# A change to a kernel

A Trainium2 kernel in Tile. Each change is traced through the code before it is run; then its result is given, and at the end why.

## The inputs

From the reference program:

~~~python
D_MODEL = 1024
BATCH = 1
SEQ = 1024
DEPTH = 1
DEC_BATCH = 8
DEC_SEQ = 1
PAST_LEN = 2048
PAGE_SIZE = 128
HEAD_DIM = 64
HEADS_PER_GROUP = 4
ATTN_GROUPS = ((128, 1), (512, 4), (2048, 16))
N_ATTN_GROUPS = len(ATTN_GROUPS)
ATTN_WIDTH = N_ATTN_GROUPS * HEADS_PER_GROUP * HEAD_DIM
ATTN_OUT_WIDTH = HEADS_PER_GROUP * HEAD_DIM
SSM_CH_PER_GROUP = 16
SSM_STATE = 64
SSM_WIDTH = D_MODEL // 2
SSM_GROUPS = SSM_WIDTH // SSM_CH_PER_GROUP
D_FF = 2816
DT_MIN = 0.01
DT_MAX = 0.1
RMS_EPS = 1e-6
Q_BLOCK = 128
COL_Q = SSM_WIDTH
COL_K = COL_Q + ATTN_WIDTH
COL_V = COL_K + ATTN_WIDTH
COL_GATE_SSM = COL_V + ATTN_WIDTH
COL_GATE_ATTN = COL_GATE_SSM + D_MODEL
IN_WIDTH = COL_GATE_ATTN + D_MODEL
kernel_name = "gated_s5_dilated_attn_macaron_step"
~~~

The reference program's inputs, by name, type and shape:

~~~text
x_prompt: float32 [1, 1024, 1024]
x_sample: float32 [8, 1, 1024]
cache_kv_w128: float32 [1, 8, 128, 2, 4, 64]
cache_kv_w512: float32 [1, 8, 512, 2, 4, 64]
cache_kv_w2048: float32 [1, 8, 2048, 2, 4, 64]
state_ssm_re: float32 [1, 8, 32, 64]
state_ssm_im: float32 [1, 8, 32, 64]
g_ffn1: float32 [1, 1024]
w1_gate: float32 [1, 1024, 2816]
w1_up: float32 [1, 1024, 2816]
w1_down: float32 [1, 2816, 1024]
g_mix: float32 [1, 1024]
w_in: float32 [1, 1024, 4864]
g_q: float32 [1, 3, 64]
g_k: float32 [1, 3, 64]
ssm_a_re: float32 [1, 32, 64]
ssm_a_im: float32 [1, 32, 64]
ssm_log_dt: float32 [1, 32]
ssm_b_re: float32 [1, 32, 64, 16]
ssm_b_im: float32 [1, 32, 64, 16]
ssm_c_re: float32 [1, 32, 16, 64]
ssm_c_im: float32 [1, 32, 16, 64]
ssm_d: float32 [1, 512]
w_glu: float32 [1, 512, 512]
b_glu: float32 [1, 512]
w_ssm_proj: float32 [1, 512, 1024]
w_attn_proj: float32 [1, 256, 1024]
w_o: float32 [1, 1024, 1024]
g_ffn2: float32 [1, 1024]
w2_gate: float32 [1, 1024, 2816]
w2_up: float32 [1, 1024, 2816]
w2_down: float32 [1, 2816, 1024]
~~~

## The kernel

This version passes the check below. Parts that the changes do not touch are left out, as marked.

~~~python
import math
from contextlib import ExitStack
import numpy as np
import concourse.bass as bass
import concourse.tile as tile
from concourse import mybir
F32 = mybir.dt.float32
F32R = mybir.dt.float32r
I32 = mybir.dt.int32
AF = mybir.ActivationFunctionType
ALU = mybir.AluOpType
PSUM = bass.MemoryType.PSUM
D = 1024
KT = 8
NT = 1032
CH = 344
# ... lines 17 to 22 stand in the diff
LN2 = math.log(2.0)
RC = (0.9999999722595986, -0.5000001942512718, 0.3752462980896746, -0.31223542387747644)
WIN = (128, 512, 2048)
DIL = (1, 4, 16)
GB = (1, 1, 1, 1, 1, 1, 1, 0)
# ... lines 28 to 32 left out
XB = 5
# ... lines 34 to 41 left out
INS = ['x_prompt', 'x_sample', 'cache_kv_w128', 'cache_kv_w512', 'cache_kv_w2048', 'state_ssm_re', 'state_ssm_im',
       'g_ffn1', 'w1_gate', 'w1_up', 'w1_down', 'g_mix', 'w_in', 'g_q', 'g_k', 'ssm_a_re', 'ssm_a_im', 'ssm_log_dt',
       'ssm_b_re', 'ssm_b_im', 'ssm_c_re', 'ssm_c_im', 'ssm_d', 'w_glu', 'b_glu', 'w_ssm_proj', 'w_attn_proj', 'w_o',
       'g_ffn2', 'w2_gate', 'w2_up', 'w2_down']
# ... lines 46 to 50 left out
class Step:
# ... lines 52 to 54 left out
    def consts(s):
# ... lines 56 to 58 left out
        s.ident = s.cst.tile([128, 128], F32, name="ident")
        nc.vector.tensor_scalar(s.ident, ip, 0.0, None, op0=ALU.is_equal)
        s.ones = s.cst.tile([128, 128], F32, name="ones")
# ... lines 62 to 70 left out
        s.gains = s.cst.tile([128, 3, KT], F32, name="gains")
        for z, nm in enumerate(('g_ffn1', 'g_mix', 'g_ffn2')):
            nc.gpsimd.dma_start(s.gains[:, z], s.i[nm].rearrange("o (k p) -> p (o k)", p=128))
        s.gqk = s.cst.tile([128, 2, 3], F32, name="gqk")
        for z, nm in enumerate(('g_q', 'g_k')):
# ... lines 76 to 80 left out
    def rsq(s, pool, p, scale, n=CH):
        nc = s.nc
        v, r0, t, e = (pool.tile([128, CH], F32, name=f"rs{z}", bufs=1)[:, :n] if n == CH else
                       pool.tile([128, n], F32, name=f"rn{z}", bufs=2) for z in range(4))
        nc.scalar.activation(v, p, AF.Identity, scale=scale, bias=s.eps)
        nc.scalar.activation(r0, v.bitcast(I32), AF.Exp, scale=-0.5 * LN2 / 8388608.0, bias=s.seed)
        nc.scalar.activation(t, r0, AF.Square)
        nc.vector.tensor_mul(v, v, t)
        nc.vector.tensor_scalar(e, v, 1.0, None, op0=ALU.subtract)
        nc.vector.tensor_scalar(t, e, RC[3], RC[2], op0=ALU.mult, op1=ALU.add)
        nc.vector.tensor_mul(t, t, e)
        nc.vector.scalar_tensor_tensor(t, t, RC[1], e, op0=ALU.add, op1=ALU.mult)
        nc.vector.scalar_tensor_tensor(e, t, RC[0], r0, op0=ALU.add, op1=ALU.mult)
        return e
    def norm(s, pool, c, z, xT, ah, al):
        nc = s.nc
        ss = pool.tile([128, CH], F32, name="ss", bufs=1)
        for k in range(KT):
            if k == 0:
                nc.scalar.activation(ss, xT[c][:, k], AF.Square)
            else:
                sq = pool.tile([128, CH], F32, name="sq", bufs=2)
                nc.scalar.activation(sq, xT[c][:, k], AF.Square)
                (nc.gpsimd if k <= PN[z] else nc.vector).tensor_add(ss, ss, sq)
        p = s.pt.tile([128, 512], F32, name="pT")
        nc.tensor.matmul(p[:, :CH], s.ones, ss, start=True, stop=True)
        s.scaled(pool, c, z, xT, ah, al, s.rsq(pool, p[:, :CH], 1.0 / D))
# ... lines 108 to 114 left out
    def loadw(s, src, k=KT, d=0):
        nc = s.nc
        raw = s.wp.tile([128, KT, 128], F32, name="raw", bufs=2)
        dst = raw[:, :k]
        nc.sync.dma_start(dst.rearrange("p (d k) q -> p d (k q)", d=d) if d else dst, src)
        s.shift()
        h = s.wp.tile([128, KT, 128], F32R, name="wh", bufs=4)
        l = s.wp.tile([128, KT, 128], F32R, name="wl", bufs=4)
        with s.tc.high_priority(offset=WP):
            nc.scalar.copy(h[:, :k], raw[:, :k])
            nc.vector.tensor_sub(l[:, :k], raw[:, :k], h[:, :k])
        return h, l
    def colw(s, w, c0, k=KT):
        return s.loadw(w[0].rearrange("(k p) f -> p k f", p=128)[:, :, c0:c0 + 128], k)
    def mm3(s, p, W, A, kts, first=True, last=True):
# ... lines 130 to 137 left out
    def dense(s, W, c, kts=None, A=None):
        p = s.pm.tile([128, 512], F32, name="pm")
        s.mm3(p[:, :CH], W, A or (s.ah[c], s.al[c]), kts or [(k, k) for k in range(KT)])
        return p[:, :CH]
    def new_act(s):
        s.ah = [s.act.tile([128, KT, CH], F32R, name=f"ah{c}") for c in range(NCH)]
        s.al = [s.act.tile([128, KT, CH], F32R, name=f"al{c}") for c in range(NCH)]
    def ffn(s, hp, tmp, wg, wu, wd, xT, after, fill=None, lg=4):
        nc = s.nc
        H = {}
        def gateup(f):
            Wg, Wu = s.pre or (s.colw(wg, 128 * f), s.colw(wu, 128 * f))
            s.pre = None
            hh = hp.tile([128, NCH, CH], F32R, name="hh")
            hl = hp.tile([128, NCH, CH], F32R, name="hl")
            for c in range(NCH):
                pg, pu = s.dense(Wg, c), s.dense(Wu, c)
                h = tmp.tile([128, CH], F32, name="h")
                nc.scalar.activation(h, pg, AF.Silu)
                nc.vector.tensor_mul(h, h, pu)
                nc.scalar.copy(hh[:, c], h)
                nc.vector.tensor_sub(hl[:, c], h, hh[:, c])
            H[f] = hh, hl
        def down(fs):
            W = [s.loadw(wd[0][128 * f:128 * f + 128, :].rearrange("p (m q) -> p m q", q=128)) for f in fs]
            last = fs[-1] == NF - 1
            if last:
                order = [(m, c) for c in range(NCH) for m in range(KT)]
            else:
                order = [(m, c) for m in range(KT) for c in range(NCH)]
            for m, c in order:
                p = s.pm.tile([128, 512], F32, name="pm")[:, :CH]
                for i, f in enumerate(fs):
                    s.mm3(p, W[i], H[f], [(m, c)], i == 0, i == len(fs) - 1)
                nc.vector.scalar_tensor_tensor(xT[c][:, m], p, 0.5, xT[c][:, m], op0=ALU.mult, op1=ALU.add)
                if last:
                    after(c, m)
        for f in range(0, NF, 2):
            gateup(f)
            gateup(f + 1)
            if f and f < NF - 2:
                down((f - 2, f - 1))
            if fill:
                fill(f // 2)
        if lg < 4:
            down(range(NF - 4, NF - lg))
        down(range(NF - lg, NF))
    def pexp(s, out, x, t):
        V = s.nc.vector
# ... lines 187 to 189 left out
        V.tensor_scalar(k, k, MAGIC, None, op0=ALU.subtract)
# ... lines 191 to 195 left out
        V.tensor_scalar(ki, k, 127.0, 8388608.0, op0=ALU.add, op1=ALU.mult)
        V.scalar_tensor_tensor(out, p, 1.0, ki.bitcast(F32), op0=ALU.add, op1=ALU.mult)
    def ssm_pools(s, pp, tp):
        def t(sh, dt=F32, pool=None):
# ... lines 200 to 209 left out
        V = nc.vector
        t, _ = s.ssm_pools(tp, tp)
# ... lines 212 to 216 left out
        pa = s.pt.tile([128, 512], F32, name="pT")
        for h in range(2):
            nc.tensor.transpose(pa[:, 32 * h:32 * h + 32], a2[:, h], s.ident[:32, :32])
        are, aim = t([128, 32]), t([128, 32])
# ... lines 221 to 230 left out
        V.tensor_scalar(k, k, MAGIC, None, op0=ALU.subtract)
        c1, c2 = 6.28125, float(np.float32(1.9350051879882812e-3))
# ... lines 233 to 235 left out
        sn, cs = t([128, 32]), t([128, 32])
# ... lines 237 to 294 left out
        V = nc.vector
# ... lines 296 to 311 left out
            pc = s.pt.tile([128, 512], F32, name="pT")
# ... lines 313 to 330 left out
            pc = s.pt.tile([128, 512], F32, name="pT")
# ... lines 332 to 347 left out
    def ssm_tables(s, tp, tmp, n):
        nc = s.nc
        V, P = nc.vector, nc.gpsimd
# ... lines 351 to 360 left out
            return tmp.tile([128, CH], F32, name=nm, bufs=2 if nm in ("sq", "xn") else 1)[:, :sh]
        for g0 in (4 * n - 4, 4 * n - 2):
# ... lines 363 to 368 left out
            L = 1
# ... lines 370 to 401 left out
            pb = s.pt.tile([128, 2, 2, 128], F32, name="pT")
# ... lines 403 to 422 left out
        V, P = nc.vector, nc.gpsimd
        g0 = 4 * bt
        sl = slice(g0, g0 + 4)
        def T(nm, sh, bufs=2):
# ... lines 427 to 435 left out
        U = T("U", [128, 4, 144])
# ... lines 437 to 441 left out
        w, VT, w2 = T("w", [128, 4, 128], 1), T("VT", [128, 4, 128], 1), T("w2", [128, 4, 128], 1)
# ... lines 443 to 445 left out
            pv = s.pt.tile([128, 2, 144], F32, name="pT")
# ... lines 447 to 461 left out
        S = T("S", [128, 4, 137])
# ... lines 463 to 468 left out
        Y = T("Y", [128, 4, 136])
        for h in range(2):
            py = s.pt.tile([128, 2, 136], F32, name="pT")
# ... lines 472 to 499 left out
        p = s.pt.tile([128, 512], F32, name="pT")
# ... lines 501 to 505 left out
        p = s.pt.tile([128, 512], F32, name="pT")
# ... lines 507 to 515 left out
        V = nc.vector
        ip, ev = tp.tile([128, 256], I32, name="aip"), tp.tile([128, 128], I32, name="aev")
# ... lines 518 to 521 left out
        V.tensor_scalar(s.m12, f, 0.0, NEG, op0=ALU.is_lt, op1=ALU.mult)
        V.tensor_scalar(f, f, 128.0, NEG, op0=ALU.is_gt, op1=ALU.mult)
# ... lines 524 to 526 left out
        V.tensor_scalar(s.m3, s.m3, NEG, None, op0=ALU.mult)
# ... lines 528 to 535 left out
        two = (b > 0) if g == 0 else (b % 2 == 1) if g == 1 else False
# ... lines 537 to 543 left out
            p = s.pt.tile([128, 4, 128], F32, name="pT")
# ... lines 545 to 565 left out
            p = s.pt.tile([128, 4, 128], F32, name="pT")
# ... lines 567 to 577 left out
        p = s.pt.tile([128, 512], F32, name="pT")
# ... lines 579 to 586 left out
    def unit(s, ap, hp, g, qT, kT, vx):
        nc = s.nc
        V = nc.vector
        st_, nm = ap.tile([128, 2, 2, 8], F32, name="st"), ap.tile([128, 2, 8], F32, name="nm")
        mx, dn = st_[:, 0], st_[:, 1]
        num = ap.tile([128, 8, 128], F32, name="num", bufs=NUM)
        for b in range(8):
# ... lines 594 to 606 left out
            pt = s.pt.tile([128, 2, 2, 128], F32, name="pT")
# ... lines 608 to 612 left out
            acc = s.pacc.tile([128, 128], F32, name="acc")
            for h in range(2):
                hs = slice(64 * h, 64 * h + 64)
# ... lines 616 to 618 left out
        pm = s.pt.tile([128, 512], F32, name="pT")
# ... lines 620 to 624 left out
    def combine(s, ap, hp, nums):
        nc = s.nc
        V = nc.vector
# ... lines 628 to 630 left out
        for z in range(2):
            for g in range(3):
# ... lines 633 to 635 left out
                else:
                    r, n = 4 * g, 32 // g
                    for h in range(2):
                        src = s.m_d[hp, g, z, h]
                        if g == 1:
                            src = src.rearrange("(r f) n -> r (f n)", f=2)
# ... lines 642 to 649 left out
        w = ap.tile([16, 3, 128], F32, name="cw", bufs=1)
# ... lines 651 to 667 left out
        for hf in range(2):
            acc = s.ao[:, hp, 512 * hf:512 * hf + 512]
# ... lines 670 to 677 left out
    def sample_att(s, ap, hp):
        nc = s.nc
        V = nc.vector
        f0 = 128 * hp
# ... lines 682 to 703 left out
        ev = big()
        nc.sync.dma_start(ev[:3], s.s_d[2].rearrange("b (g f) -> g b f", g=3)[:, :, f0:f0 + 128])
        ps = s.pt.tile([128, 512], F32, name="pT")
# ... lines 707 to 714 left out
        V.tensor_reduce(dn, P, op=ALU.add, axis=mybir.AxisListType.X)
        V.reciprocal(dn, dn)
        V.tensor_scalar(P, P, dn, None, op0=ALU.mult)
        pt = s.pt.tile([128, 4, 16], F32, name="pT")
# ... lines 719 to 725 left out
        for hf in range(2):
            px = s.pt.tile([128, 4, 128], F32, name="pT")
            for b in range(4 * hf, 4 * hf + 4):
                for g in range(3):
                    nc.tensor.matmul(px[:2, b % 4], PT[:, g, 2 * b:2 * b + 2], vs[g][:, b], start=g == 0, stop=False)
                nc.tensor.matmul(px[:2, b % 4], PT[:3, 3, 2 * b:2 * b + 2], ev[:3, b], start=False, stop=True)
            nc.scalar.copy(o2[:, 4 * hf:4 * hf + 4], px[:2])
        po = s.pt.tile([128, 8, 2], F32, name="pT")
        for b in range(8):
            nc.tensor.transpose(po[:, b], o2[:, b], s.ident[:2, :2])
        for h in range(2):
            nc.vector.tensor_copy(s.ao[64 * h:64 * h + 64, hp, 1024:1032], po[64 * h:64 * h + 64, :, h])
    def run(s):
        tc, nc, i = s.tc, s.nc, s.i
        with ExitStack() as ctx:
            def pool(c, name, bufs=1, **kw):
                return c.enter_context(tc.tile_pool(name=name, bufs=bufs, reuse_waits="tile", **kw))
            s.u_d = tc.dram_tile([32, 8, 16, 128], F32, name="u_d")
            s.us_d = tc.dram_tile([512, 8], F32, name="us_d")
            s.y_d = tc.dram_tile([512, NT], F32, name="y_d")
            s.yg_d = tc.dram_tile([512, NT], F32, name="yg_d")
            s.g_d = tc.dram_tile([16, 128, NCH, CH], F32, name="g_d")
            s.m_d = tc.dram_tile([2, 3, 2, 2, 8, 128], F32, name="m_d")
            s.w_d = tc.dram_tile([2, 2, 8, 3, 128], F32, name="w_d")
            s.p_d = tc.dram_tile([128, 32], F32, name="p_d")
            s.ha_d = tc.dram_tile([128, 2, 8, 32], F32, name="ha_d")
            s.b_d = tc.dram_tile([128, 32, 128], F32, name="b_d")
            s.c_d = tc.dram_tile([128, 32, 144], F32, name="c_d")
            s.t_d = tc.dram_tile([32, 16, 240], F32, name="t_d")
# ... lines 755 to 762 stand in the diff
                if n:
                    s.pn = pool(c, "pn", n, space=PSUM)
                    s.pacc = pool(c, "pacc", acc, space=PSUM)
                    s.ps = pool(c, "ps", sc, space=PSUM)
            s.consts()
            copies = []
            for g in (2, 1, 0):
                for b in range(8):
                    n = WIN[g] - 1
                    for r0 in range(0, n, 256):
                        r1 = min(n, r0 + 256)
                        copies.append((s.o[7 + g][0, b, r0:r1].rearrange("r x h d -> r (x h d)"),
                                       i['cache_kv_w%d' % WIN[g]][0, b, r0 + 1:r1 + 1].rearrange("r x h d -> r (x h d)")))
            s.loads = 0
            def shift():
                s.loads += 1
# ... lines 779 to 784 stand in the diff
                xT = [xp.tile([128, KT, CH], F32, name=f"xT{c}") for c in range(NCH)]
                s.new_act()
                def first():
                    s.pre = s.colw(i['w1_gate'], 0), s.colw(i['w1_up'], 0)
                with ExitStack() as c_:
                    s.load_x(pool(c_, "xrp"), xT, first)
                stp = pool(c1, "stp")
                hp = pool(c1, "hp", 4)
                def after(c, m):
                    if m < KT - 1:
                        return
                    if c == 0:
                        s.new_act()
# ... lines 798 to 812 stand in the diff
        for b in range(9):
            n = 128 if b < 8 else 8
            xr = tmp.tile([128, D], F32, name="xr", bufs=XB)
            nc.sync.dma_start(xr[:n], s.i['x_prompt'][0, 128 * b:128 * b + 128, :] if b < 8 else s.i['x_sample'][:, 0, :])
            if b == 2:
                first()
            ss, sq = tmp.tile([128, 1], F32, name="xs", bufs=2), tmp.tile([128, D], F32, name="xq", bufs=1)
            if n < 128:
                nc.vector.memset(ss, 1.0)
            nc.scalar.activation(sq[:n], xr[:n], AF.Square, accum_out=ss[:n])
            r = s.rsq(tmp, ss, 1.0 / D, 1)
            dg = tmp.tile([128, 128], F32, name="dg", bufs=2)
            nc.vector.tensor_scalar(dg, s.ident, r, None, op0=ALU.mult)
            c0 = 128 * b
            pieces = []
            while c0 < 128 * b + n:
                c = c0 // CH
                c1 = min((c + 1) * CH, 128 * b + n)
                pieces.append((c, slice(c0 - c * CH, c1 - c * CH), slice(c0 - 128 * b, c1 - 128 * b)))
                c0 = c1
            for c, cs, bs in pieces:
                if c not in R:
                    R[c] = s.pm.tile([128, 512], F32, name="pm")
                nc.tensor.matmul(R[c][:, cs], s.ones, dg[:, bs], start=True, stop=True)
            for hf in range(2):
                p = s.pt.tile([128, 4, 128], F32, name="pT")
                for k in range(4):
                    nc.tensor.transpose(p[:, k, :n], xr[:n, (hf * 4 + k) * 128:(hf * 4 + k + 1) * 128], s.ident[:n, :n])
                for c, cs, bs in pieces:
# ... lines 842 to 864 stand in the diff
        for c in range(NCH):
            p = s.dense(W, c)
            g = gp.tile([128, CH], F32, name="gt", bufs=2)
            nc.scalar.activation(g, p, AF.Tanh, scale=0.5)
            nc.sync.dma_start(s.g_d[m][:, c], g)
    def qk_tile(s, ap, tmp, z, hp, g):
        nc = s.nc
        W = s.colw(s.i['w_in'], 512 + 768 * z + 256 * g + 128 * hp)
        t = ap.tile([128, NT], F32, name="qT" if z == 0 else "kT")
        for c in range(NCH):
            p = s.dense(W, c)
            tc_ = t[:, CH * c:CH * c + CH]
            nc.scalar.copy(tc_, p)
            sq = tmp.tile([128, CH], F32, name="rs0", bufs=1)
            nc.scalar.activation(sq, tc_, AF.Square)
            p2 = s.pn.tile([128, 512], F32, name="pT" if s.pn is s.pt else "pn")
            nc.tensor.matmul(p2[:, :CH], s.bones, sq, start=True, stop=True)
            r = s.rsq(tmp, p2[:, :CH], 1.0 / 64)
            nc.vector.scalar_tensor_tensor(tc_, tc_, s.gqk[:, z, g:g + 1], r, op0=ALU.mult, op1=ALU.mult)
        return t
    def v_tile(s, ap, hp, g):
        W = s.colw(s.i['w_in'], 512 + 1536 + 256 * g + 128 * hp)
        t = ap.tile([128, NT], F32, name="vT", bufs=1)
# ... lines 888 to 894 stand in the diff
        def gates(n):
            for _ in range(n):
                s.gate(gp, s.ngate)
                s.ngate += 1
        def head(hp, g):
# ... lines 900 to 910 stand in the diff
                        psum(c, 3, 5)
                        s.pn = s.pt
                        with ExitStack() as c_:
                            s.att_setup(pool(c_, "atmp"))
                        up, kp = pool(c, "up"), pool(c, "kp")
                        s.ssm_setup(kp)
                        sp = pool(c, "sp", 2)
                        for m in range(4):
                            s.u_tile(up, m)
                        for bt in range(8):
                            s.ssm_batch(sp, bt)
                            gates(GB[bt])
                        s.ssm_finish(sp)
                        hd = head(0, 0)
                    with ExitStack() as c:
                        psum(c, 3, 5)
                        s.glu(pool(c, "glup"))
                        gates(GG)
                    ap = pool(cp, "ap", 2)
                    with ExitStack() as c:
                        psum(c, 3, 1, 1, 1, 1)
                        order = [(hp, g) for hp in range(2) for g in range(3)]
                        for n, (hp, g) in enumerate(order):
# ... lines 934 to 938 left out
                            nums.append(s.unit(ap, hp, g, qT, kT, vx))
                            if n < 5:
                                hd = head(*order[n + 1])
# ... lines 942 to 945 left out
                with ExitStack() as c:
                    psum(c, 5, 3)
                    yp = pool(c, "yp", side="right")
                    s.combine(ap, 1, nums)
# ... lines 950 to 976 stand in the diff
        ut, us = up.tile([128, 8, 128], F32, name="ut"), up.tile([128, 8], F32, name="us", bufs=2)
        for ch in range(NCH):
            p = s.dense(W, ch)
            nn = 43 if ch < 2 else 42
            nc.scalar.copy(ut[:, :, 43 * ch:43 * ch + nn].rearrange("p j n -> p n j"),
                           p[:, :8 * nn].rearrange("p (n j) -> p n j", j=8))
            if ch == 2:
                nc.scalar.copy(us, p[:, 336:344])
# ... lines 985 to 989 left out
    def ssm_proj(s, ap, tmp, yp):
        nc = s.nc
        gh, gl = yp.tile([128, 4, NT], F32R, name="gh"), yp.tile([128, 4, NT], F32R, name="gl")
        ys = ap.tile([128, 4, 8], F32, name="ys", bufs=1)
        nc.sync.dma_start(ys, s.yg_d.rearrange("(m p) n -> p m n", p=128)[:, :, 1024:1032])
        for m in range(4):
            parts = [(ys[:, m], gh[:, m, 1024:1032], gl[:, m, 1024:1032])]
            for hf in range(2):
                y = ap.tile([128, 4, 128], F32, name="P", bufs=2)
                nc.sync.dma_start(y, s.yg_d[128 * m:128 * m + 128, 512 * hf:512 * hf + 512].rearrange("p (j n) -> p j n", j=4))
                parts.append([y.rearrange("p j n -> p n j")] + [
                    t[:, m, 0:1024].rearrange("p (n j) -> p n j", j=8)[:, :, 4 * hf:4 * hf + 4] for t in (gh, gl)])
            for a, h, l in parts:
                nc.scalar.mul(h, a, 0.5)
                nc.vector.scalar_tensor_tensor(l, a, 0.5, h.bitcast(F32), op0=ALU.mult, op1=ALU.subtract)
        s.part = [s.act.tile([128, KT, CH], F32, name=f"ah{c}") for c in range(NCH)]
        for m in range(KT):
            W = s.colw(s.i['w_ssm_proj'], 128 * m, 4)
            for ch in range(NCH):
                cs = slice(CH * ch, CH * ch + CH)
                g = tmp.tile([128, CH], F32, name=f"rs{(3 * m + ch) % 4}", bufs=1)
                nc.sync.dma_start(g, s.g_d[m][:, ch])
                p = s.dense(W, ch, [(k, k) for k in range(4)], (gh[:, :, cs], gl[:, :, cs]))
                nc.vector.scalar_tensor_tensor(s.part[ch][:, m], g, 1.0, p, op0=ALU.add, op1=ALU.mult)
    def attn_proj(s, tmp, oh, ol, ch):
        nc = s.nc
        cs = slice(CH * ch, CH * ch + CH)
# ... lines 1017 to 1023 stand in the diff
            nc.vector.scalar_tensor_tensor(g, g, 1.0, p, op0=ALU.add, op1=ALU.mult)
# ... lines 1025 to 1040 stand in the diff
def kernel(**inputs):
    import concourse.bacc as _bacc
    from concourse.bass_utils import run_bass_kernel_spmd as _run
    nc = _bacc.Bacc("TRN2", target_bir_lowering=False, num_devices=1)
    arrays, args = {}, []
    for name in INS:
        a = np.ascontiguousarray(inputs[name])
        arrays[f"in_{name}_dram"] = a
        args.append(nc.dram_tensor(f"in_{name}_dram", a.shape, mybir.dt.from_np(a.dtype), kind="ExternalInput").ap())
    for i, shape in enumerate(OUTS):
        args.append(nc.dram_tensor(f"out_{i}_dram", shape, F32, kind="ExternalOutput").ap())
# ... lines 1052 to 1055 left out
~~~

## The check

Each version is built for the chip and then run in the instruction-level simulator with its race detector on. The run must end, and the outputs must be finite and agree with the reference within bounds. A version can fail by a data race, a semaphore race, a deadlock, NaN or inf, wrong values, a read of memory that it has not written, or a refusal by the build. The simulator fills memory that was never written with NaN and refuses most reads of bytes that still belong to an earlier tile. Tile gives a tile its slot at its first write; tiles of one tag take their slots in the order in which the code first writes them, while other ready work may be reordered; a deadlock over slots is found when the kernel is built.

## Change 1, to the kernel above

~~~diff
--- before.py
+++ after.py
@@ -17,6 +17,7 @@
 NCH = 3
 DFF = 2816
 NF = DFF // 128
+NP = NF // 2
 EPS = 1e-6
 NEG = -1e30
 MAGIC = 12582912.0
@@ -755,8 +756,8 @@
             s.r_d = tc.dram_tile([128, 32, 2, 128], F32, name="r_d")
             s.s_d = tc.dram_tile([3, 8, 768], F32, name="s_d")
             s.x_d = tc.dram_tile([NCH, 128, KT, CH], F32, name="x_d")
+            s.hs_d = tc.dram_tile([9, NP, 128, 2, CH], F32, name="hs_d")
             s.cst = pool(ctx, "cst")
-            s.wp = pool(ctx, "wp")
             s.act = pool(ctx, "act")
             def psum(c, a, b, n=0, acc=0, sc=0):
                 s.pm, s.pt = pool(c, "pm", a, space=PSUM), pool(c, "pt", b, space=PSUM)
@@ -779,6 +780,8 @@
                 if copies and s.loads > SH:
                     tc.keep_in_program_order(nc.scalar.dma_start(*copies.pop(0)))
             s.shift = shift
+            s.cw = ExitStack()
+            s.wp = pool(s.cw, "wp")
             with ExitStack() as c1:
                 psum(c1, 6, 2)
                 xp, tmp = pool(c1, "xp"), pool(c1, "tmp", 2)
@@ -798,15 +801,24 @@
                     s.norm(tmp, c, 1, xT, s.ah, s.al)
                     nc.sync.dma_start(s.x_d[c], xT[c])
                 s.ffn(hp, tmp, i['w1_gate'], i['w1_up'], i['w1_down'], xT, after, lambda n: s.ssm_tables(stp, tmp, n), LG)
-            with ExitStack() as c4:
-                xT, tmp = s.mix(psum, c4)
-                psum(c4, 6, 2)
-                hpc = ExitStack()
-                hp = pool(hpc, "hp2", 4)
-                s.ffn(hp, tmp, i['w2_gate'], i['w2_up'], i['w2_down'], xT, lambda c, m: s.store_x(tmp, xT, c, m))
-                while copies:
-                    shift()
-                hpc.close()
+            s.mix(psum)
+            s.wq, s.nq = pool(ctx, "wq"), 0
+            psum(ctx, 6, 2)
+            with ExitStack() as c6:
+                hp = pool(c6, "hp2")
+                c2, c01 = ExitStack(), ExitStack()
+                x2, tmp, x01 = pool(c2, "x2"), pool(c2, "tmp2", 2), pool(c01, "x01")
+                xT = [(x2 if c == 2 else x01).tile([128, KT, CH], F32, name=f"xT{c}") for c in range(NCH)]
+                s.join(pool, tmp, xT)
+                s.ep = pool(ctx, "ep", side="right")
+                s.wprep(i['w2_gate'], i['w2_up'])
+                s.out_norm(tmp, xT)
+                c01.close()
+                s.ep2 = pool(ctx, "ep2", side="right")
+                s.ffn_up(pool, c6, c2, hp)
+            s.ffn_down(pool(ctx, "wd", side="right"), pool(ctx, "yo"), i['w2_down'])
+            while copies:
+                shift()
     def load_x(s, tmp, xT, first):
         nc = s.nc
         R = {}
@@ -842,23 +854,6 @@
                     (nc.vector.tensor_copy if hf else nc.scalar.copy)(xT[c][:, 4 * hf:4 * hf + 4, cs], p[:, :, bs])
             if b in (2, 5, 8):
                 s.scaled(tmp, b // 3, 0, xT, s.ah, s.al, R[b // 3][:, :CH])
-    def store_x(s, tmp, xT, c, m):
-        nc = s.nc
-        if m % 4 < 3:
-            return
-        f0 = 128 * (m - 3)
-        for t0 in range(0, CH, 128):
-            n = min(128, CH - t0)
-            xr = tmp.tile([128, 4, 128], F32, name="xr", bufs=6)
-            p = s.pt.tile([128, 4, 128], F32, name="pT")
-            for k in range(4):
-                nc.tensor.transpose(p[:n, k], xT[c][:, m - 3 + k, t0:t0 + n], s.ident)
-            (nc.vector.tensor_copy if t0 == 128 else nc.scalar.copy)(xr[:n], p[:n])
-            g0 = c * CH + t0
-            k = min(n, 1024 - g0)
-            nc.sync.dma_start(s.o[0][0][g0:g0 + k, f0:f0 + 512], xr[:k].rearrange("p a b -> p (a b)"))
-            if k < n:
-                nc.sync.dma_start(s.o[1][:, 0, f0:f0 + 512], xr[k:n].rearrange("p a b -> p (a b)"))
     def gate(s, gp, m):
         nc = s.nc
         W = s.colw(s.i['w_in'], 2816 + 128 * m)
@@ -888,7 +883,7 @@
         for c in range(NCH):
             s.nc.scalar.copy(t[:, CH * c:CH * c + CH], s.dense(W, c))
         return t
-    def mix(s, psum, ctx):
+    def mix(s, psum):
         tc, nc, i = s.tc, s.nc, s.i
         def pool(c, name, bufs=1, **kw):
             return c.enter_context(tc.tile_pool(name=name, bufs=bufs, reuse_waits="tile", **kw))
@@ -900,11 +895,12 @@
             qT, kT, vT = s.qk_tile(qp, tmp, 0, hp, g), s.qk_tile(qp, tmp, 1, hp, g), s.v_tile(qp, hp, g)
             return qT, kT, vT, s.make_v(qp, hp, g, vT)
         s.ngate = 0
-        with ExitStack() as c2:
-            aop = pool(c2, "aop", side="right")
+        with s.cw:
+            s.cao = ExitStack()
+            aop = pool(s.cao, "aop", side="right")
             s.ao = aop.tile([128, 2, NT], F32, name="ao")
-            gp, tmp = pool(c2, "gp", side="right"), pool(c2, "tmpq", 2, side="right")
             with ExitStack() as cp:
+                gp, tmp = pool(cp, "gp", side="right"), pool(cp, "tmpq", 2, side="right")
                 with ExitStack() as c0:
                     qp = pool(c0, "qp", 2, side="right")
                     with ExitStack() as c:
@@ -950,27 +946,59 @@
                     gates(16 - s.ngate)
                     s.sample_att(ap, 1)
                     s.ssm_proj(ap, tmp, yp)
-            xp, tmp2 = pool(ctx, "xp2"), pool(ctx, "tmp2", 2)
-            xT = [xp.tile([128, KT, CH], F32, name=f"xT{c}") for c in range(NCH)]
-            with ExitStack() as c:
-                psum(c, 6, 2)
-                yp = pool(c, "yp", side="right")
-                oh, ol = yp.tile([128, 2, NT], F32R, name="oh"), yp.tile([128, 2, NT], F32R, name="ol")
-                for hp in range(2):
-                    nc.scalar.copy(oh[:, hp], s.ao[:, hp])
-                    nc.vector.tensor_sub(ol[:, hp], s.ao[:, hp], oh[:, hp])
-                for c in range(NCH):
-                    nc.sync.dma_start(xT[c], s.x_d[c])
-                s.ah, s.al = [None] * NCH, [None] * NCH
-                s.attn_proj(tmp, oh, ol, 0)
-                s.attn_proj(tmp, oh, ol, 1)
-                s.wo(tmp2, xT, 0)
-                s.attn_proj(tmp, oh, ol, 2)
-                s.wo_norm(tmp2, xT, 0)
-                for c in (1, 2):
-                    s.wo(tmp2, xT, c)
-                    s.wo_norm(tmp2, xT, c)
-        return xT, tmp2
+    def join(s, pool, tmp, xT):
+        nc = s.nc
+        for c in range(NCH):
+            nc.sync.dma_start(xT[c], s.x_d[c])
+        s.ah, s.al = [None] * NCH, [None] * NCH
+        wa = [s.i['w_attn_proj'][0].rearrange("(k p) f -> p k f", p=128)[:, :, 512 * z:512 * z + 512] for z in range(2)]
+        wo = [s.i['w_o'][0].rearrange("(k p) f -> p k f", p=128)[:, :, 128 * m:128 * m + 128] for m in range(KT)]
+        s.wj = s.stream([(w, 2) for w in wa] * 2 + [(w, 0) for w in wo] + [(w, 2) for w in wa] + [(w, 0) for w in wo] * 2)
+        with s.cao as c:
+            yp = pool(c, "yp", side="right")
+            oh, ol = yp.tile([128, 2, NT], F32R, name="oh"), yp.tile([128, 2, NT], F32R, name="ol")
+            for hp in range(2):
+                nc.scalar.copy(oh[:, hp], s.ao[:, hp])
+                nc.vector.tensor_sub(ol[:, hp], s.ao[:, hp], oh[:, hp])
+            s.attn_proj(tmp, oh, ol, 0)
+            s.attn_proj(tmp, oh, ol, 1)
+            s.wo(xT, 0)
+            s.attn_proj(tmp, oh, ol, 2)
+    def stream(s, srcs):
+        nc = s.nc
+        q = []
+        def get(src, d):
+            n = s.nq
+            s.nq += 1
+            raw = s.wq.tile([128, KT, 128], F32, name=f"r{n % 2}")
+            nc.sync.dma_start(raw.rearrange("p (d k) q -> p d (k q)", d=d) if d else raw, src)
+            s.shift()
+            h, l = (s.wq.tile([128, KT, 128], F32R, name=f"w{4 + (2 * n + z) % 6}") for z in range(2))
+            s.parts(raw, h, l)
+            return h, l
+        for a in srcs[:2]:
+            q.append(get(*a))
+        for n in range(len(srcs)):
+            if n + 2 < len(srcs):
+                q.append(get(*srcs[n + 2]))
+            yield q.pop(0)
+    def out_norm(s, tmp, xT):
+        side = []
+        def step(n):
+            for _ in range(n):
+                while side and next(side[0], 0) == 0:
+                    side.pop(0)
+        side.append(s.wo_norm(tmp, xT, 0))
+        s.wo(xT, 1, step)
+        step(99)
+        for _ in range(3):
+            next(s.prep[0])
+        side += [s.wo_norm(tmp, xT, 1)]
+        s.wo(xT, 2, step)
+        for _ in s.prep[0]:
+            step(1)
+        step(99)
+        s.norm2 = s.wo_norm(tmp, xT, 2)
     def u_tile(s, up, m):
         nc = s.nc
         W = s.colw(s.i['w_in'], 128 * m)
@@ -1017,7 +1045,7 @@
         s.ah[ch], s.al[ch] = (s.act.tile([128, KT, CH], F32R, name=nm) for nm in (("al0", "al1"), ("al2", "ah0"), ("ah1", "al0"))[ch])
         for m in range(KT):
             if m % 4 == 0:
-                W = s.loadw(s.i['w_attn_proj'][0].rearrange("(k p) f -> p k f", p=128)[:, :, 128 * m:128 * m + 512], 8, 2)
+                W = next(s.wj)
             g = tmp.tile([128, CH], F32, name=f"rs{m % 4}", bufs=1)
             nc.sync.dma_start(g, s.g_d[8 + m][:, ch])
             p = s.dense(W, ch, [(4 * k + m % 4, k) for k in range(2)], (oh[:, :, cs], ol[:, :, cs]))
@@ -1025,16 +1053,452 @@
             (nc.gpsimd if m % PA == 1 else nc.vector).tensor_add(g, g, s.part[ch][:, m])
             nc.scalar.copy(s.ah[ch][:, m], g)
             (nc.gpsimd if m % PS == 1 else nc.vector).tensor_sub(s.al[ch][:, m], g, s.ah[ch][:, m])
-    def wo(s, tmp, xT, c):
+    def wo(s, xT, c, step=None):
         nc = s.nc
         A = s.ah[c], s.al[c]
         for m in range(KT):
-            W = s.colw(s.i['w_o'], 128 * m)
-            p = s.dense(W, c, A=A)
+            p = s.dense(next(s.wj), c, A=A)
             nc.vector.scalar_tensor_tensor(xT[c][:, m], p, 0.5, xT[c][:, m], op0=ALU.mult, op1=ALU.add)
+            if step:
+                step(2)
+    SLOT = {'B11': 'al1', 'B21': 'ah2', 'B22': 'al2', 'T1': 'ah0', 'T2': 'e0', 'T3': 'e1', 'T4': 'al0', 'D0': 'ah1', 'D1': 'e2'}
+    def slot(s, name, sh, dt):
+        return (s.ep2 if name == 'e2' else s.ep if name[0] == 'e' else s.act).tile(sh, dt, name=name)
+    def parts(s, x, hi, lo):
+        s.nc.scalar.copy(hi, x)
+        s.nc.vector.tensor_sub(lo, x, hi)
     def wo_norm(s, tmp, xT, c):
-        s.ah[c], s.al[c] = (s.act.tile([128, KT, CH], F32R, name=nm) for nm in (("al1", "ah2"), ("al2", "ah0"), ("ah1", "al0"))[c])
-        s.norm(tmp, c, 2, xT, s.ah, s.al)
+        nc = s.nc
+        V = nc.vector
+        nc.gpsimd.dma_start(s.x_d[c], xT[c])
+        ss = tmp.tile([128, CH], F32, name="ss", bufs=1)
+        for k in range(KT):
+            if k == 0:
+                nc.scalar.activation(ss, xT[c][:, k], AF.Square)
+            else:
+                sq = tmp.tile([128, CH], F32, name="sq", bufs=2)
+                nc.scalar.activation(sq, xT[c][:, k], AF.Square)
+                (V if k % 2 else nc.gpsimd).tensor_add(ss, ss, sq)
+            if k % 4 == 3:
+                yield 1
+        p = s.pt.tile([128, 512], F32, name="pT")
+        nc.tensor.matmul(p[:, :CH], s.ones, ss, start=True, stop=True)
+        r = s.rsq(tmp, p[:, :CH], 1.0 / D)
+        yield 1
+        for k in range(KT):
+            V.scalar_tensor_tensor(xT[c][:, k], xT[c][:, k], s.gains[:, 2, k:k + 1], r, op0=ALU.mult, op1=ALU.mult)
+            if k % 4 == 3:
+                yield 1
+        lo, hi = xT[c][:, 0:4], xT[c][:, 4:8]
+        def put(name, x):
+            s.ops[name] = t = s.slot(s.SLOT[name], [128, 2, 4, CH], F32R)
+            s.parts(x, t[:, 0], t[:, 1])
+        if c == 0:
+            s.ops, s.xn0 = {}, (lo, hi)
+            put('B11', lo)
+            yield 1
+            put('B21', hi)
+        elif c == 1:
+            b11, b21 = s.xn0
+            V.tensor_sub(b11, lo, b11)
+            V.tensor_sub(lo, hi, lo)
+            yield 1
+            put('B22', hi)
+            yield 1
+            V.tensor_sub(hi, hi, b11)
+            put('T2', hi)
+            yield 1
+            put('T3', lo)
+            yield 1
+            put('T1', b11)
+            yield 1
+            V.tensor_sub(b21, b21, hi)
+            put('T4', b21)
+        else:
+            put('D0', lo)
+            yield 1
+            put('D1', hi)
+    def wsl(s, n, sh=None, dt=F32R):
+        return (s.wq if n[0] != 'x' else s.wd).tile(sh or [128, KT, 128], dt, name=n)
+    def wprep(s, wg, wu):
+        V = s.nc.vector
+        s.W = [{} for _ in range(NF)]
+        def steps(f):
+            W = s.W[f]
+            raw = []
+            for z, w in enumerate((wg, wu)):
+                r = s.wsl(f"r{(2 * f + 2 + z) % 4}", dt=F32)
+                s.nc.sync.dma_start(r, w[0].rearrange("(k p) f -> p k f", p=128)[:, :, 128 * f:128 * f + 128])
+                s.shift()
+                raw.append(r)
+            g, u = raw
+            def put(names, x, n):
+                h, l = s.wsl(f"w{n}"), s.wsl(f"w{n + 1}")
+                s.parts(x, h, l)
+                for k, n in enumerate(names):
+                    W[n] = h[:, 4 * k:4 * k + 4], l[:, 4 * k:4 * k + 4]
+            yield 1
+            put(('A11', 'A12'), g, 2 * (f % 2))
+            yield 1
+            S = s.wsl("r4", dt=F32)
+            V.tensor_add(S[:, 0:4], u[:, 0:4], u[:, 4:8])
+            V.tensor_sub(S[:, 4:8], S[:, 0:4], g[:, 0:4])
+            yield 1
+            put(('S1', 'S2'), S, 4)
+            yield 1
+            V.tensor_sub(S[:, 0:4], g[:, 0:4], u[:, 0:4])
+            V.tensor_sub(S[:, 4:8], g[:, 4:8], S[:, 4:8])
+            yield 1
+            put(('S3', 'S4'), S, 6)
+            yield 1
+            put(('A21', 'A22'), u, 8)
+        s.prep = [steps(f) for f in range(NF)]
+    def mmk(s, p, W, B, n, first=True):
+        nc = s.nc
+        for k in range(n):
+            for z, (w, a) in enumerate(((0, 0), (0, 1), (1, 0))):
+                nc.tensor.matmul(p, W[w][:, k], B[:, a, k], start=first and k == 0 and z == 0, stop=k == n - 1 and z == 2,
+                                 skip_group_check=True)
+    def ffn_up(s, pool, ctx, first, hp):
+        nc = s.nc
+        V = nc.vector
+        O = s.ops
+        todo = [s.norm2]
+        ct = ExitStack()
+        ap, sp = pool(ct, "upt"), None
+        def step(n=1):
+            for _ in range(n):
+                while todo and next(todo[0], 0) == 0:
+                    todo.pop(0)
+        def bank():
+            return s.pm.tile([128, 512], F32, name="pm")[:, :CH]
+        def u(nm, bufs=1):
+            return ap.tile([128, CH], F32, name=nm, bufs=bufs)
+        def second(j, h1, h2):
+            def put(i, n, x):
+                t = sp.tile([128, 2, 2, CH], F32R, name="hs", bufs=2)
+                s.parts(x, t[:, :n, 0], t[:, :n, 1])
+                nc.gpsimd.dma_start(s.hs_d[i:i + n, j].rearrange("i p z n -> p i (z n)"),
+                                    t[:, :n].rearrange("p i z n -> p i (z n)").bitcast(F32))
+            put(4, 2, h1[:, 0::2])
+            yield 1
+            T = sp.tile([128, 4, CH], F32, name="hT", bufs=1)
+            V.tensor_sub(T[:, 0], h1[:, 1], h1[:, 0])
+            V.tensor_sub(T[:, 1], h2[:, 1], T[:, 0])
+            yield 1
+            put(0, 2, T[:, 0:2])
+            yield 1
+            V.tensor_sub(T[:, 2], h2[:, 1], h1[:, 1])
+            V.tensor_sub(T[:, 3], h2[:, 0], T[:, 1])
+            yield 1
+            put(2, 2, T[:, 2:4])
+            yield 1
+            put(6, 2, h2[:, 0:2])
+            yield 1
+            put(8, 1, h2[:, 2:3])
+        H = {}
+        def direct(f, nxt=lambda: None):
+            W, h = s.W[f], H[f]
+            pg, pu = bank(), bank()
+            s.mmk(pg, W['A11'], O['D0'], 4)
+            s.mmk(pg, W['A12'], O['D1'], 4, False)
+            sl = u("sl", 2)
+            nc.scalar.activation(sl, pg, AF.Silu)
+            step()
+            nxt()
+            nxt()
+            s.mmk(pu, W['A21'], O['D0'], 4)
+            s.mmk(pu, W['A22'], O['D1'], 4, False)
+            V.tensor_mul(h[:, 2], sl, pu)
+        for f in range(NF):
+            W = s.W[f]
+            if f == 2:
+                ct.close()
+                first.close()
+                sp, ap = pool(ctx, "upa"), pool(ctx, "upb")
+            H[f] = h = hp.tile([128, NCH, CH], F32, name="h", bufs=3)
+            def nxt():
+                if f + 1 < NF:
+                    next(s.prep[f + 1])
+            nxt()
+            a = bank()
+            s.mmk(a, W['A11'], O['B11'], 4)
+            p1 = u("p1")
+            nc.scalar.copy(p1, a)
+            if f != 1:
+                next(s.prep[f], None)
+            b = bank()
+            s.mmk(b, W['S2'], O['T2'], 4)
+            U = u("U")
+            V.tensor_add(U, b, p1)
+            step()
+            d = bank()
+            s.mmk(d, W['S3'], O['T3'], 4)
+            v = u("v")
+            V.tensor_add(v, d, U)
+            step()
+            c = bank()
+            s.mmk(c, W['S1'], O['T1'], 4)
+            c22 = u("c22")
+            V.tensor_add(c22, c, v)
+            if f != 1:
+                nxt()
+            s.mmk(a, W['A12'], O['B21'], 4, False)
+            sl = u("sl", 2)
+            nc.scalar.activation(sl, a, AF.Silu)
+            step()
+            if f == 1:
+                step(20)
+                direct(0)
+                next(s.prep[1], None)
+                nxt()
+            def p4():
+                s.mmk(d, W['A22'], O['T4'], 4, False)
+                c21 = u("cc", 2)
+                V.tensor_add(c21, d, U)
+                V.tensor_mul(h[:, 0], sl, c21)
+            def p3():
+                s.mmk(c, W['S4'], O['B22'], 4, False)
+                c12 = u("cc", 2)
+                V.tensor_add(c12, c, U)
+                nc.scalar.activation(c12, c12, AF.Silu)
+                V.tensor_mul(h[:, 1], c12, c22)
+            x, y = (p3, p4) if f == 1 else (p4, p3)
+            x()
+            if f != 1:
+                nxt()
+                nxt()
+            y()
+            if f == 1:
+                nxt()
+                nxt()
+            step()
+            if f:
+                direct(f, nxt)
+            else:
+                step(2)
+                nxt()
+                nxt()
+            if f % 2:
+                todo.append(second(f // 2, H[f - 1], h))
+        step(20)
+    def ffn_down(s, wd, yo, w):
+        nc = s.nc
+        V = nc.vector
+        s.wd = wd
+        GR = [list(range(0, 4)), list(range(4, 8)), list(range(8, NP))]
+        HI = {'P5': 0, 'P6': 1, 'P7': 2, 'P4': 3, 'P1': 4, 'd1': 5, 'P2': 6, 'P3': 7, 'd2': 8}
+        A = {}
+        for nm, x, y in (('ah0', 'P1', 'P2'), ('ah1', 'P5', 'P6'), ('ah2', 'P7', 'P4'), ('al1', 'lo', 'hi'), ('al0', 'P3', 'x')):
+            t = s.slot(nm, [128, 2, 4, CH], F32)
+            A[x], A[y] = t[:, 0], t[:, 1]
+        todo = []
+        hn, rn, sn = [0], [0], [0]
+        def step(n=1):
+            for _ in range(n):
+                while todo and next(todo[0], 0) == 0:
+                    todo.pop(0)
+        def hload(name, js):
+            q = nc.sync if hn[0] < 4 else nc.gpsimd
+            t = s.slot(('e0', 'e1', 'e2', 'al2')[hn[0] % 4], [128, 4, 2, CH], F32R)
+            hn[0] += 1
+            q.dma_start(t[:, :len(js)].rearrange("p j z n -> p j (z n)").bitcast(F32),
+                        s.hs_d[HI[name], js[0]:js[0] + len(js)].rearrange("j p z n -> p j (z n)"))
+            return t
+        SETS = {'wa': ('w0', 'w1', 'x0', 'x1'), 'wb': ('w4', 'w5', 'w6', 'w7'), 'ws': ('w2', 'w3', 'w8', 'w9'),
+                'rd': ('r0', 'r1', 'r2', 'r3', 'r4', 'x2', 'x3', 'x4', 'x5')}
+        def wsplit(x, nm, e):
+            if nm == 'ws':
+                e = sn[0] % 4
+                sn[0] += 1
+            if nm == 'wc':
+                n = SETS['rd'][(rn[0] + e) % 9]
+            else:
+                n = SETS[nm][e]
+            t = s.wsl(n, [128, 2, 4, 128])
+            h, l = t[:, 0], t[:, 1]
+            s.parts(x, h.rearrange("p m q -> p (m q)"), l.rearrange("p m q -> p (m q)"))
+            return h, l
+        def run(terms, ev, order=0):
+            p = [s.pm.tile([128, 512], F32, name="pm")[:, :CH] for _ in range(4)]
+            n = len(terms)
+            terms = list(enumerate(terms))
+            for e, m in ([(e, m) for m in range(4) for e in range(n)] if order else [(e, m) for e in range(n) for m in range(4)]):
+                W, t, jj = terms[e][1]
+                for z, (wz, az) in enumerate(((0, 0), (0, 1), (1, 0))):
+                    nc.tensor.matmul(p[m], W[wz][:, m], t[:, jj, az], start=e == 0 and z == 0, stop=e == n - 1 and z == 2,
+                                     skip_group_check=True)
+                if order and e == n - 1:
+                    ev(m, p[m])
+            if not order:
+                for m in range(4):
+                    ev(m, p[m])
+            step(3)
+        def acc(name, g):
+            def ev(m, p):
+                if g == 0:
+                    (V.tensor_copy if m % 2 else nc.scalar.copy)(A[name][:, m], p)
+                else:
+                    V.tensor_add(A[name][:, m], p, A[name][:, m])
+            return ev
+        def half(y, x):
+            V.scalar_tensor_tensor(y, x, 0.5, y, op0=ALU.mult, op1=ALU.add)
+        def out(c, mh, y, ms=range(4)):
+            ms = list(ms)
+            n4 = len(ms)
+            for t0 in range(0, CH, 128):
+                n = min(128, CH - t0)
+                xr = yo.tile([128, 4, 128], F32, name="xr", bufs=3)
+                p = s.pt.tile([128, 4, 128], F32, name="pT")
+                for k, m in enumerate(ms):
+                    nc.tensor.transpose(p[:n, k], y[:, m, t0:t0 + n], s.ident)
+                (V.tensor_copy if t0 == 128 and n4 < 4 else nc.scalar.copy)(xr[:n, :n4], p[:n, :n4])
+                g0 = c * CH + t0
+                k = min(n, 1024 - g0)
+                f0 = 512 * mh + 128 * ms[0]
+                f1 = f0 + 128 * n4
+                nc.sync.dma_start(s.o[0][0][g0:g0 + k, f0:f1], xr[:k, :n4].rearrange("p a b -> p (a b)"))
+                if k < n:
+                    nc.sync.dma_start(s.o[1][:, 0, f0:f1], xr[k:n, :n4].rearrange("p a b -> p (a b)"))
+        def plus(name, c, mh):
+            nc.sync.dma_start(A['x'], s.x_d[c][:, 4 * mh:4 * mh + 4])
+            V.scalar_tensor_tensor(A[name], A[name], 0.5, A['x'], op0=ALU.mult, op1=ALU.add)
+        def early():
+            plus('lo', 2, 0)
+            yield 1
+            plus('hi', 2, 1)
+            yield 1
+            V.tensor_add(A['P2'], A['P1'], A['P2'])
+            plus('P2', 0, 0)
+            yield 1
+        def u12(x, y):
+            V.tensor_add(A[x], A[x], A[y])
+        def late():
+            u12('P6', 'P1')
+            yield 1
+            u12('P3', 'P6')
+            u12('P3', 'P5')
+            yield 1
+            plus('P3', 1, 0)
+            yield 1
+            u12('P7', 'P6')
+            u12('P5', 'P7')
+            yield 1
+            plus('P5', 1, 1)
+            yield 1
+            u12('P4', 'P7')
+            plus('P4', 0, 1)
+        half0, half1 = slice(0, 512), slice(512, 1024)
+        for g, js in enumerate(GR):
+            last = g == len(GR) - 1
+            raw = [[None, None] for _ in js]
+            for z in range(2):
+                for e, j in enumerate(js):
+                    x = s.wsl(SETS['rd'][rn[0] % 9], [128, D], F32)
+                    rn[0] += 1
+                    nc.sync.dma_start(x, w[0][128 * (2 * j + z):128 * (2 * j + z) + 128, :])
+                    s.shift()
+                    raw[e][z] = x
+            def ops(z, h, nm):
+                return [wsplit(r[z][:, h], nm, e) for e, r in enumerate(raw)]
+            def two(X, Y, t):
+                return [(W[z], t[z], e) for e, W in enumerate(zip(X, Y)) for z in range(2)]
+            def S(nm, e, f):
+                x = wd.tile([128, 512], F32, name=nm)
+                f(x, raw[e])
+                return x
+            def sums():
+                return [S(f"S{e}", e, lambda x, r: V.tensor_add(x, r[0][:, half1], r[1][:, half1])) for e in range(len(js))]
+            def prod(X, name, nm="ws"):
+                t = hload(name, js)
+                return [((wsplit(x, nm, e) if nm else x), t, e) for e, x in enumerate(X)]
+            if not last:
+                A1 = ops(0, half0, "wa")
+                run(prod(A1, 'P1', None), acc('P1', g))
+                A2 = ops(1, half0, "wb")
+                run(prod(A2, 'P2', None), acc('P2', g))
+                td = hload('d1', js), hload('d2', js)
+                run(two(A1, A2, td), acc('lo', g))
+                A1, A2 = ops(0, half1, "wa"), ops(1, half1, "wb")
+                run(two(A1, A2, td), acc('hi', g))
+                if g == 1:
+                    todo.append(early())
+                run(prod(A2, 'P4', None), acc('P4', g))
+                X = sums()
+                run(prod(X, 'P5'), acc('P5', g))
+                for r, x in zip(raw, X):
+                    V.tensor_sub(x, x, r[0][:, half0])
+                run(prod(X, 'P6'), acc('P6', g))
+                t = hload('P7', js)
+                W3 = []
+                for e in range(len(js)):
+                    x = S(f"S{4 + e % 2}", e, lambda x, r: V.tensor_sub(x, r[0][:, half0], r[0][:, half1]))
+                    W3.append((wsplit(x, "ws", e), t, e))
+                run(W3, acc('P7', g))
+                for r, x in zip(raw, X):
+                    V.tensor_sub(x, r[1][:, half0], x)
+                run(prod(X, 'P3'), acc('P3', g))
+                if g == 1:
+                    step(20)
+                    todo.append(late())
+                    step()
+                continue
+            p1, u, v = A['P1'], A['P6'], A['P7']
+            A1 = ops(0, half0, "wa")
+            X = sums()
+            run(prod(A1, 'P1', None), lambda m, p: nc.scalar.copy(p1[:, m], p))
+            W = prod(X, 'P5')
+            def ev(m, p):
+                half(A['P3'][:, m], p)
+                half(A['P5'][:, m], p)
+            step(20)
+            run(W, ev)
+            for r, x in zip(raw, X):
+                V.tensor_sub(x, x, r[0][:, half0])
+            W = prod(X, 'P6')
+            def ev(m, p):
+                V.tensor_add(u[:, m], p, p1[:, m])
+            run(W, ev)
+            X3 = [S(f"S{3 + e}", e, lambda x, r: V.tensor_sub(x, r[0][:, half0], r[0][:, half1])) for e in range(len(js))]
+            W = prod(X3, 'P7')
+            def ev(m, p):
+                V.tensor_add(v[:, m], p, u[:, m])
+            run(W, ev)
+            half(A['P5'], v)
+            out(1, 1, A['P5'])
+            half(A['P4'], v)
+            A22 = ops(1, half1, "wb")
+            W = prod(A22, 'P4', None)
+            def ev(m, p):
+                half(A['P4'][:, m], p)
+            run(W, ev)
+            out(0, 1, A['P4'])
+            for r, x in zip(raw, X):
+                V.tensor_sub(x, r[1][:, half0], x)
+            W = prod(X, 'P3')
+            half(A['P3'], u)
+            def ev(m, p):
+                half(A['P3'][:, m], p)
+            run(W, ev)
+            out(1, 0, A['P3'])
+            A12 = ops(1, half0, "wc")
+            W = prod(A12, 'P2', None)
+            half(A['P2'], p1)
+            def ev(m, p):
+                half(A['P2'][:, m], p)
+            run(W, ev)
+            out(0, 0, A['P2'])
+            td = hload('d1', js), hload('d2', js)
+            A21 = ops(0, half1, "ws")
+            def ev(m, p):
+                half(A['lo'][:, m], p)
+            run(two(A1, A12, td), ev)
+            out(2, 0, A['lo'])
+            def ev(m, p):
+                half(A['hi'][:, m], p)
+                if m % 2:
+                    out(2, 1, A['hi'], (m - 1, m))
+            run(two(A21, A22, td), ev, 1)
 def step_kernel(tc, *aps):
     ins = dict(zip(INS, aps[:len(INS)]))
     Step(tc, ins, aps[len(INS):]).run()
~~~

### Trace

1. Hunks in order.
 - `NP = NF // 2` = 11.
 - `hs_d` is a DRAM tile [9, 11, 128, 2, 344]. `wp` moves to the stack `s.cw`.
 - `run` replaces the second `ffn` with `mix`, `join`, `wprep`, `out_norm`, `ffn_up` and `ffn_down`. The new pool names in `run` are wq, x2, x01, ep, ep2, wd and yo.
 - `store_x` goes; its work moves to `out`.
 - `mix` leaves `aop` open in `s.cao`; gp and tmpq move into `cp`.
 - `join`, `stream` and `out_norm` are added. `attn_proj` and `wo` take weights from `s.wj`.
 - `wo_norm` becomes a generator filling act tags and e0, e1, e2.
 - `ffn_up` and `ffn_down` do seven block products on chunks 0 and 1, and plain products on chunk 2.

2. Pool nesting. Left side: cst, act, wp, then mix; `with s.cw` ends wp before wq opens. Then come hp2, x2, tmp2 and x01; x01 closes first, upt opens, and at f = 2 `ct.close()` precedes `first.close()`. Right side: aop and yp close with `s.cao`, then ep, ep2 and wd open. Each side closes last-in first-out.

3. Space, bytes per partition. act 6·11008 = 66048; wq has r0–r4 and w0–w9, 15·4096 = 61440. In `join`: x2 and x01 33024, hp2 3·4128 = 12384, tmp2 1376 + 2752 + 5504 = 9632, ao with oh and ol 24768. Sum 207296 of about 212992, leaving 5696 for cst. In `out_norm`, ep (22016) replaces the 24768. In `ffn_down`: 127488 + 33024 + wd 36864 + yo 6144 = 203520. The printed cst tiles (ident, ones, gains, gqk) are near 1.2 KiB; the rest of cst is left out, so the margin stays a small residual risk.

4. `stream`. Item n uses r{n%2} and w4–w9 in three pairs; `get` runs two ahead, so n, n+1 and n+2 are live, and the pair of n−1 has had its last reader traced before `next`. The list has 4+8+2+16 = 30 items. Attention calls take 2 each in the order 0, 1, wo 0, 2, wo 1, wo 2, which matches.

5. Act tags in `join`. `s.part` sits in ah0, ah1, ah2. Call 0 writes al0 and al1; call 1 writes al2 and ah0 after part 0 was read; call 2 writes ah1 and al0 after `wo(xT, 0)` read al0. B11→al1 and B21→ah2 follow call 2, so both are past their last readers.

6. Does T4 take al0 too early? `wo_norm` for c = 1 yields ten times, and T4 comes at the eleventh `next`. `step(2)` per m reaches it at m = 5 of `wo(xT, 2)`, while m = 6, 7 still read al[2] = al0. The T4 writes must wait for those matmuls. Can those matmuls wait on T4? At m = 5 the generator yields item 27 with items 28 and 29 already fetched and split, so their ACT and DVE work precedes T4 in code. Their pm banks (six) are those of m = 0 and 1, evacuated earlier. The adds of m = 6, 7 come after the matmuls and feed only the c = 2 norm. No cycle; Tile delays T4. B22→al2 and T1→ah0 follow all of `wo(xT, 1)`.

7. Algebra of the operands. `b11` becomes B12−B11 = T1, `lo` becomes B22−B12 = T3, `hi` becomes B22−T1 = T2, and `b21` becomes B21−T2 = T4 with reversed sign. B11 and B21 are split before being overwritten in x01, and B22 before `hi` changes. Weights: S1 = A21+A22, S2 = S1−A11, S3 = A11−A21, S4 = A12−S2. Then c22 = S1T1+S3T3+U with U = A11B11+S2T2; c21 adds A22·T4, which suits the reversed sign; c12 = S1T1+S4B22+U. All four blocks are right.

8. Reopened banks. `s.mmk(a, W['A12'], O['B21'], 4, False)` adds into a bank read by `nc.scalar.copy(p1, a)`. The Trainium skill's PSUM page says a matmul without the first flag adds where the bit is set, that ScalarE reads leave the bits alone, and that a synchronised mid-group read is allowed. Each pm tile is a whole bank, so another group's start cannot clear these bits. d and c behave the same.

9. `prep` counts. A generator yields six times and ends on the seventh `next`. f = 0: one at the top, one after c, two between p4 and p3, two at the end: six. f = 1: one, one after `direct(0)`, two after y, two inside `direct`: six. f ≥ 2: one, one, two, two. For f ≥ 1 the seventh is `next(s.prep[f], None)`, so no StopIteration escapes there. S1/S2 of f+1 are written after b and c, and S3/S4 after p3. Raw pairs alternate r2,r3 / r0,r1. No early overwrite.

10. `norm2` has seven pieces; f = 0 gives six steps, and f = 1 gives `step(20)` before `direct(0)` reads D0 and D1. It ends before tmp2 and x2 close. `second(0)` is appended at the end of f = 1 and first stepped at f = 2, after `sp` is bound.

11. `h` has three buffers. `second` needs seven nexts, with five steps per f. The oldest h's last read is its fourth piece, before the third successor's first write in p4; the newer h is finished by the second step of the next odd f. The closing `step(20)` drains j = 10.

12. `hs_d` indices: T1, T2 → 0, 1; T3, T4 → 2, 3; h1 chunks 0, 2 → 4, 5; h2 chunks 0, 1, 2 → 6, 7, 8. `HI` maps P5, P6, P7, P4, P1, d1, P2, P3, d2 to these. All eleven j are written. The loads bitcast F32R to F32, so no DMA cast arises on the sync queue. Whether the builder accepts a DMA-filled F32R matmul operand rests on code not printed.

13. `ffn_down` rings. Groups have 4, 4, 3 pairs. Raw ring of nine: g0 0–7, g1 8,0–6, g2 7,8,0–3; `wc` takes (22+e)%9 = 4, 5, 6 = r4, x2, x3, outside g2's raw. `ws` cycles four slots with each split traced after the previous product. h loads cycle e0, e1, e2, al2; d1, d2 of g0 in e2, al2 are read by both `two` runs before P6 reuses e2.

14. Accumulators. `early` starts after lo, hi, P1 and P2 of g1. `late` starts after P3; its first step does P6 += P1 before g2 overwrites P1, and `step(20)` ends it before P5, P6 and P7 change. Then g2 adds half of P5 to C12 and C22, and of u, v, P4, P3, p1 and P2 in their blocks. Each matches step 7's formula plus `x_d`, which `wo_norm` stored before scaling.

15. Output rows: c = 2, t0 = 256 gives g0 = 944, n = 88, k = 80, and eight rows to `s.o[1]`. The final run covers m pairs (0,1) and (2,3). Every DVE add has at most one PSUM input.

16. Weighing. No fault was found in slots, order, algebra or counts. The riskiest new access, T4 into al0 during `wo(xT, 2)`, is closed by `q.append(get(*srcs[n + 2]))`, which puts the last weights ahead of it. Residual risk is the space margin and the unseen builder check on F32R. The forecast is a pass.

Verdict before the run: it passes the check (chance of passing: 75 in 100).

### Result

The version passed the check. It also gave the right result on a Trainium2 chip.

## Why change 1 passed

A near version deadlocked:

~~~text
DeadlockException: Deadlock detected!
Tile r0_17062 (needed by I-17063, InstDMACopy from kernel.py::1127) is waiting for a slot of tag 'r0' (without tag= or offset=, a tile's tag is its name) of pool 'wq' (bufs=1); all of that tag's slots are held by r0_16759.
Tile w0_16761 (needed by I-16763, InstTensorCopy from kernel.py::1064) is waiting for a slot of tag 'w0' (without tag= or offset=, a tile's tag is its name) of pool 'wq' (bufs=1); all of that tag's slots are held by w0_16755.
[cut]
~~~

From that version to this one:

~~~diff
--- before.py
+++ after.py
@@ -971,8 +971,8 @@
             n = s.nq
             s.nq += 1
-            raw = s.wq.tile([128, KT, 128], F32, name=f"r{n % 5}")
+            raw = s.wq.tile([128, KT, 128], F32, name=f"r{n % 2}")
             nc.sync.dma_start(raw.rearrange("p (d k) q -> p d (k q)", d=d) if d else raw, src)
             s.shift()
-            h, l = (s.wq.tile([128, KT, 128], F32R, name=f"w{(2 * n + z) % 10}") for z in range(2))
+            h, l = (s.wq.tile([128, KT, 128], F32R, name=f"w{4 + (2 * n + z) % 6}") for z in range(2))
             s.parts(raw, h, l)
             return h, l
@@ -991,7 +991,11 @@
         side.append(s.wo_norm(tmp, xT, 0))
         s.wo(xT, 1, step)
-        side.append(s.prep[0])
-        side.append(s.wo_norm(tmp, xT, 1))
+        step(99)
+        for _ in range(3):
+            next(s.prep[0])
+        side += [s.wo_norm(tmp, xT, 1)]
         s.wo(xT, 2, step)
+        for _ in s.prep[0]:
+            step(1)
         step(99)
         s.norm2 = s.wo_norm(tmp, xT, 2)
@@ -1436,5 +1440,7 @@
                 run(prod(X, 'P3'), acc('P3', g))
                 if g == 1:
+                    step(20)
                     todo.append(late())
+                    step()
                 continue
             p1, u, v = A['P1'], A['P6'], A['P7']
~~~

The place that could most easily have broken is where the `w_o` stream and the preparation of the first gate weights share `wq`, one slot per tag.

In the near version `stream` used `r{n % 5}` and `w{(2 * n + z) % 10}`, while `s.prep[0]` was stepped inside `s.wo(xT, 2, step)`. At m = 0 its first two pieces split A11 into w0 and w1. At m = 1, `get` fetched item 25: 25 % 5 = 0 and 50 % 10 = 0, so r0 and w0. `direct(0)` still has to read A11, and it needs D0, which needs the whole of `wo(xT, 2)`, item 25 included.

The message fits: w0_16761 waits for w0_16755 (likely item 25 and A11), and r0_17062 (likely `steps(1)`) waits behind r0_16759, item 25's raw tile that could not be split.

Now `name=f"r{n % 2}"` and `w{4 + (2 * n + z) % 6}` confine the stream to r0, r1 and w4–w9. `for _ in range(3)` touches only r2, r3, w0, w1 and r4. The remaining pieces, which write w4–w9, come at `for _ in s.prep[0]`, after the stream's last reader. The rule, from the message and the check's text: a waiting tile must not hold up the work that frees its slot.

The trace in hindsight. The forecast rests most on step 4, which gives the stream's tags ("r{n%2} and w4–w9 in three pairs") and its two-ahead fetch, but that step tests the stream only against itself. Step 9 counts the prep pieces inside `ffn_up`; its six calls at f = 0 advance `prep[1]`. The three `next(s.prep[0])` calls beside a live stream, where the near version deadlocked, were not tested. Step 16 names T4 into al0 as the riskiest access; that check is sound, but the near version's message points to w0 and r0.

The result settles the doubts of steps 3 and 12: the space fits, and the build takes the F32R operands filled by DMA.

To carry over. When two weight streams share single-slot tags and one runs ahead inside the other's loop, list each one's tags for every overlapping trip, and check that no tag found in both lists is held by a tile whose last reader depends on the other stream finishing.
